# A change to a kernel

A Trainium2 kernel in raw Bass. Each change is traced through the code before it is run; then its result is given, and at the end why.

## The inputs

From the reference program:

~~~python
D_MODEL = 1024
BATCH = 1
SEQ = 256
DEPTH = 2
N_HEADS = 16
HEAD_DIM = D_MODEL // N_HEADS
D_FF = 4 * D_MODEL
N_A_LAYERS = DEPTH // 2
N_B_LAYERS = DEPTH - N_A_LAYERS
MOBA_BLOCK = 256
MOBA_TOPK = 3
MOBA_Q_CHUNK = 16
FOX_Q_BLOCK = 128
RMS_EPS = 1e-6
NEG_INF = -1e30
DEPTH_2 = 1
EXPAND = 2
D_MIX = EXPAND * D_MODEL
D_SSD = D_MIX // 2
D_MLA = D_MIX - D_SSD
SSD_HEAD_DIM = 64
SSD_HEADS = D_SSD // SSD_HEAD_DIM
SSD_GROUPS = 2
SSD_HPG = SSD_HEADS // SSD_GROUPS
SSD_STATE = 128
CONV_WIDTH = 4
CHUNK = 128
MLA_HEADS = 8
QK_NOPE = 64
QK_ROPE = 32
QK_DIM = QK_NOPE + QK_ROPE
V_HEAD = D_MLA // MLA_HEADS
Q_LORA = 384
KV_LORA = 256
ROPE_THETA = 10000.0
Q_BLOCK = 128
D_FF_2 = 2816
N_MOD = 9
EPS = 1e-6
D_CONV = D_SSD + 2 * SSD_GROUPS * SSD_STATE
IN_WIDTHS = (D_SSD, D_SSD, SSD_GROUPS * SSD_STATE, SSD_GROUPS * SSD_STATE,
             SSD_HEADS, Q_LORA, KV_LORA, QK_ROPE)
D_IN_PROJ = sum(IN_WIDTHS)
IN_SPLITS = tuple(int(v) for v in np.cumsum(IN_WIDTHS)[:-1])
def setup_inputs(seed=0):
    out = dict(first_inputs(seed))
    for name, value in second_inputs(seed + 1).items():
        if name != "x":
            out[name + "_2"] = value
    return out
def setup_inputs(seed=0):
    import zlib
    import numpy as np
    out = dict(_drawn_inputs(seed))
    spreads = {}
    factors = {'attn_norm': 8.0,
     'kv_norm': 8.0,
     'mlp_norm': 3.275,
     'final_norm': 2.708,
     'conv_b_2': 7.442,
     'd_skip_2': 7.442,
     'ssd_norm_w_2': 3.302,
     'q_norm_w_2': 8.0,
     'kv_norm_w_2': 3.142,
     'mla_norm_w_2': 3.257,
     'norm_ffn2_2': 3.438}
    for name, (base, spread) in spreads.items():
        noise = np.random.default_rng([zlib.crc32(name.encode()), seed]).standard_normal(out[name].shape)
        drawn = base * np.exp(spread * noise) if base else spread * noise
        out[name] = __import__('jax').numpy.asarray(drawn.astype(out[name].dtype))
    for name, factor in factors.items():
        out[name] = (out[name] * factor).astype(out[name].dtype)
    return out
~~~

## The kernel

This version passes the check below. Parts that the changes do not touch are left out, as marked.

~~~python
import itertools
from contextlib import ExitStack
import numpy as np
import concourse.bass as bass
from concourse import mybir
ALU = mybir.AluOpType
ACT = mybir.ActivationFunctionType
AX_X = mybir.AxisListType.X
F32 = mybir.dt.float32
F32R = mybir.dt.float32r
I32 = mybir.dt.int32
U32 = mybir.dt.uint32
P = 128
S = 256
TT = S // P
D = 1024
CT = D // P
H = 16
DH = D // H
# ... lines 20 to 29 left out
NEG = -1e30
EPS = 1e-6
SEG = S + P
# ... lines 33 to 50 left out
N_FFN = 3 * F2 // AW
U_TAIL = U_FFN1 + N_FFN
U_X = [U_TAIL + k for k in (4, 5, 6, 9, 11, 13)]
U_UQ = U_TAIL + 7
U_KV = [U_TAIL + 10, U_TAIL + 12]
U_Z = U_TAIL + 14
# ... lines 57 to 62 left out
MLP_BODY = 3
# ... lines 64 to 96 left out
def build(nc, t_in, out):
    g = t_in
    with ExitStack() as ctx:
        def sb(name, shape, dt=F32):
            return ctx.enter_context(nc.sbuf_tensor(name, shape, dt))
        def sem(name):
            return ctx.enter_context(nc.semaphore(name))
# ... lines 104 to 111 left out
        hh = sb("hh", [P, MLP_BODY, 2, S], F32R)
        hl = sb("hl", [P, MLP_BODY, 2, S], F32R)
        work = sb("work", [P, 6 * SEG])
        stage = sb("stage", [P, 11264])
# ... lines 116 to 124 stand in the diff
        wf = sb("wf", [P, CT, H])
        wfh = sb("wfh", [P, CT, H], F32R)
        wfl = sb("wfl", [P, CT, H], F32R)
# ... lines 128 to 131 left out
        sums = sb("sums", [P, 8])
# ... lines 133 to 137 left out
        rinv = sb("rinv", [P, TT, H])
        aexp = sb("aexp", [P, H])
        sm = sb("sm", [P, 8, TT * H])
        rowc = sb("rowc", [P, SEG], F32R)
        rowf = sb("rowf", [P, SEG])
        selr = sb("selr", [P, H], F32R)
        selq = sb("selq", [P, H], F32R)
        trig = sb("trig", [P, 4, 2 * TT * 16])
        posi = sb("posi", [P, TT], I32)
        afold = sb("afold", [P, (ADA0 + ADA1) * 32])
        place = sb("place", [P, 32 + 2 * 96])
        ps = ctx.enter_context(nc.psum_tensor("ps", [P, 8, 512], F32))
        ah, al = a2[:, :, 0], a2[:, :, 1]
        wflat = work[:]
        hr = wflat[:, 0:512]
        hs = wflat[:, 512:1024]
        tb = wflat[:, 0:2 * SEG].rearrange("p (b n) -> p b n", b=2)
        pb = wflat[:, 2 * SEG:4 * SEG].rearrange("p (b n) -> p b n", b=2)
        pt = wflat[:, 4 * SEG:6 * SEG].rearrange("p (b n) -> p b n", b=2)
        pt4 = xn[:].rearrange("p t n -> p (t n)")[:, 0:4 * SEG].rearrange("p (b n) -> p b n", b=4)
# ... lines 158 to 161 left out
        bias = ([st[:, 2048 + SEG * q:2048 + SEG * q + SEG] for q in range(5)]
                + [st[:, 8192 + SEG * q:8192 + SEG * q + SEG] for q in range(5)]
                + [wflat[:, SEG * q:SEG * q + SEG] for q in (0, 1, 4)]
                + [st[:, 10240 + SEG * q:10240 + SEG * q + SEG] for q in range(2)]
                + [wflat[:, SEG * 5:SEG * 6]])
# ... lines 167 to 179 left out
        cb = st[:, 8192:8192 + 2 * SEG].rearrange("p (g n) -> p g n", g=2)
        sq_scratch = st[:, 9216:10240].rearrange("p (t n) -> p t n", t=TT)
        bc = nB[:].rearrange("p (c n) -> p c n", c=4)
        p_low, p_full = wflat[:, 1024:1536], wflat[:, 1536:2048]
        tmp2 = wflat[:, 1024:2048].rearrange("p (b n) -> p b n", b=2)
        rope = wflat[:, 1024:2048].rearrange("p (k n) -> p k n", k=4)
        rB = gB[:, 0:S]
        g_low, g_full, u_low, u_full = (st[:, 4096 + 512 * k:4608 + 512 * k] for k in range(4))
        fscr = st[:, 0:4096].rearrange("p (k n) -> p k n", k=8)
        nac = sm[:, 7, :].rearrange("p (t h) -> p t h", t=TT)
        def conv_buf(u):
            return wflat[:, 512 * (u % 2):512 * (u % 2) + 512].rearrange("p (q n) -> p q n", q=2)
        def conv_w(tap, c):
            j = COL_B["conv_w_2"] + 12 * tap + c
            return vB[:, j:j + 1]
# ... lines 195 to 197 left out
        w_used = sem("w_used")
# ... lines 199 to 203 left out
        ident_done = sem("ident_done")
# ... lines 205 to 208 left out
        const = sem("const")
# ... lines 210 to 232 left out
        dstep = sem("dstep")
# ... lines 234 to 293 left out
        row_f = sem("row_f")
        crow_hi = sem("crow_hi")
        crow_done = sem("crow_done")
        wf_hi = sem("wf_hi")
        wf_done = sem("wf_done")
        sel_done = sem("sel_done")
# ... lines 300 to 321 left out
        mq_tok = sem("mq_tok")
        conv0 = sem("conv0")
        conv_acc = sem("conv_acc")
        conv_out = sem("conv_out")
# ... lines 326 to 331 stand in the diff
        row_ps = sem("row_ps")
        dec_exp = sem("dec_exp")
        dec_m = sem("dec_m")
        y_done = sem("y_done")
        y_added = sem("y_added")
        y_ready = sem("y_ready")
        ssd_sq = sem("ssd_sq")
        mla_sq = sem("mla_sq")
# ... lines 340 to 362 left out
        def bank(b, n=512):
            return ps[:, b, 0:n]
# ... lines 365 to 370 left out
        TOK_END = [U_ATT0 + U_V + 4, U_ATT1 + U_V + 4, U_TAIL + 4]
# ... lines 372 to 375 left out
        RES_END = [U_MLP0, U_ATT1, U_MLP1, U_FFN1, U_TAIL, U_FFN2, U_END]
# ... lines 377 to 380 left out
        def outer_blocks(o):
            return o.rearrange("p (k n) -> p k n", k=3)[:, 0:3:2]
        def unit_size(n):
            if U_TAIL <= n < U_TAIL + 4:
# ... lines 385 to 400 left out
        def _(sp):
# ... lines 402 to 482 left out
            d_units(U_TAIL, win, 0, 4, slice(TAIL0, TAIL0 + TAILW))
# ... lines 484 to 509 left out
        def _(pool):
            G = nc.gpsimd
            n = [0]
            def link(ins):
                n[0] += 1
                ins.then_inc(pstep, 1)
                pool.wait_ge(pstep, n[0])
            def add_mask(tile):
                return G.tensor_tensor(outer_blocks(tile), outer_blocks(tile),
# ... lines 519 to 538 stand in the diff
                        allow_small_or_imprecise_dtypes=True))
            link(G.iota(base[:, P:SEG], pattern=[[1, S]], base=0, channel_multiplier=0,
                        allow_small_or_imprecise_dtypes=True))
            link(add_mask(base))
            for h in range(H):
# ... lines 544 to 546 left out
                G.tensor_scalar(bias[h], base, slope * DH ** 0.5, None, ALU.mult).then_inc(bias_done, 1)
            pool.wait_ge(bias_done, H)
            link(G.memset(place[:], 0.0))
            link(G.tensor_copy(place[:, 96:128], ident[:, 0:32]))
            for q in range(1, 3):
                link(G.tensor_tensor(place[:, 96:128], place[:, 96:128], ident[:, 32 * q:32 * q + 32], ALU.add))
            G.tensor_tensor(place[:, 96:128], place[:, 96:128], ident[:, 96:128], ALU.add).then_inc(place_done, 1)
# ... lines 554 to 561 left out
                with pool.Fori(b0 + 1, b0 + count) as b:
                    for c in range(CT):
                        fetch(b, c, b * CT + (c - ADA_RING + 1))
            pool.wait_ge(pv_done, H)
# ... lines 566 to 571 stand in the diff
            done = [0]
            def split(n, s, size=UNIT):
                act.wait_ge(w_landed[s], landed(n, s))
                if not isinstance(n, int) or n >= RING:
                    act.wait_ge(w_used, used(n))
                A.activation(whi[:, s, 0:size], raw[:, s, 0:size], ACT.Copy).then_inc(w_hi, 1)
# ... lines 578 to 591 left out
            def spare_split(size=UNIT):
# ... lines 593 to 595 left out
                A.activation(bhf[:, 0:size], raw[:, s, 0:size], ACT.Copy).then_inc(w_hi, 1)
                done[0] += 1
            def split_half(v, first_done):
# ... lines 599 to 604 left out
                A.activation(whi[:, s, cols], raw[:, s, cols], ACT.Copy).then_inc(w_hi if v else first_done, 1)
                done[0] += v
            def square(j):
                for t in range(TT):
# ... lines 609 to 612 left out
                    A.activation(xn[:, t], x[:, t], ACT.Square, accum_out=sums[:, t:t + 1]).then_inc(sq_done, 1)
            def gained(stage_name, dst, gain, shift=None, npairs=4, bank_of=TBANK, ntiles=CT, first=0):
                for j in range(first, npairs):
# ... lines 616 to 619 left out
                    for q in range(n):
# ... lines 621 to 623 left out
                        if shift is None:
                            ins = A.activation(dst[:, c], src, ACT.Copy, scale=gain(c))
                        else:
                            if j >= 2 and q == 0:
                                act.wait_ge(in_ready, PAIR0[stage_name] + j - 1)
                            ins = A.activation(tmp2[:, j % 2, q * S + n0:(q + 1) * S], src, ACT.Identity, scale=gain(c),
                                               bias=shift(c))
                    ins.then_inc(in_hi, 1)
            def scale_rows(idx):
                act.wait_ge(r_ready, idx + 1)
                A.activation(xn[:, 1], x[:, 1], ACT.Copy, scale=newt[:, 2, 1:2]).then_inc(xn1_done, 1)
            def gate_copy(k, factor):
                act.wait_ge(gate_ps, k + 1)
                A.activation(gB[:], banks(0, D), ACT.Copy, scale=factor).then_inc(gate_done, 1)
            def part_squares(b, t):
                for v in range(2):
                    cols = slice(512 * v, 512 * v + 512)
                    ins = part_square(b, t, v)
                    if b == 0:
                        act.wait_ge(xg_part, 2 * t + v + 1)
                        ins = A.activation(fscr[:, 4 + 2 * t + v], xn[:, t, cols], ACT.Square, scale=D ** -0.5,
                                           accum_out=sums[:, 4 + 2 * t + v:5 + 2 * t + v])
# ... lines 646 to 649 left out
            def root_table():
                A.activation(newt[:, 4, 3:4], ident[:, 0:1], ACT.Sqrt)
            def half_gained(gain, shift):
                act.wait_ge(half_tr, 1)
                for c in range(2):
                    ins = A.activation(tmp2[:, 0, c * S:c * S + P], ps[:, TBANK[0], c * S:c * S + P], ACT.Identity,
                                       scale=gain(c), bias=shift(c))
                ins.then_inc(half_hi, 1)
            def part_square(b, t, v):
                cols = slice(512 * v, 512 * v + 512)
                act.wait_ge(x_part, 4 * b + 2 * t + v + 1)
                return A.activation(fscr[:, 2 * t + v] if b == 0 else xn[:, t, cols], x[:, t, cols], ACT.Square,
                                    scale=D ** -0.5, accum_out=sums[:, 2 * t + v:2 * t + v + 1])
            def entry(stage_name, gain, shift):
                b, k = PART[stage_name], ENTRY[stage_name]
                def squares(v):
                    cols = slice(512 * v, 512 * v + 512)
                    ins = part_square(b, 1, v)
                    if b == 0:
                        act.wait_ge(xg_part, 3 + v)
                        ins = A.activation(fscr[:, 6 + v], xn[:, 1, cols], ACT.Square, scale=D ** -0.5,
                                           accum_out=sums[:, 6 + v:7 + v])
                    return ins
                def half_gained(t):
                    for c0, c1 in HALF_GROUPS[t][1 - t:]:
# ... lines 675 to 678 left out
                        for c in range(c0, c1):
                            ins = A.activation(tmp2[:, c // 4, (c % 4) * P:(c % 4 + 1) * P],
                                               ps[:, HALF_BANK[t][c // 4], (c % 4) * P:(c % 4 + 1) * P], ACT.Identity,
                                               scale=gain(c), bias=shift(c))
# ... lines 683 to 704 left out
            def first_h(k, t):
                act.wait_ge(h_half_T, 2 * k + t + 1)
                A.activation(hh[:, 0, :, t * P:(t + 1) * P], by_c(ps[:, 2 + t, 0:S]),
                             ACT.Copy).then_inc(h_hi if t else h_half_hi, 1)
# ... lines 709 to 723 left out
            def plain(h0, j, dst):
                act.wait_ge(pv_done, h0 + 4 * (j + 1))
                A.activation(dst, by_c(bank(4 + j % 2)), ACT.Copy).then_inc(in_hi, 1)
# ... lines 727 to 735 left out
            def p_copy(hg, h):
# ... lines 737 to 739 left out
                A.activation(pt[:, h % 2], bank(2 + h % 2, SEG), ACT.Copy).then_inc(p_copied, 1)
            def w_copy(hg, h):
# ... lines 742 to 744 left out
                A.activation(pt4[:, h % 4], bank(2 + h % 2, SEG), ACT.Copy).then_inc(p_copied, 1)
# ... lines 746 to 764 left out
            def kv_copy(half):
# ... lines 766 to 769 left out
                A.activation(vm[:, 0].rearrange("p (h n) -> p h n", h=HM)[:, 4 * half:4 * half + 4],
                             src[:, :, NOPE:192], ACT.Copy).then_inc(mq_tok, 1)
# ... lines 772 to 799 left out
            def tok_copy(idx, b0, dst):
                act.wait_ge(w_used, TOK_END[idx])
                act.wait_ge(r_ready, idx + 1)
                A.activation(dst, banks(b0, dst.shape[1]), ACT.Copy, scale=newt[:, 2, 0:1]).then_inc(tok_copied, 1)
            def chunk(cs, used_units, b, silu, buf, between=None):
# ... lines 805 to 809 left out
                if silu:
                    A.activation(hr, bank(b), ACT.Silu).then_inc(gated, 1)
# ... lines 812 to 814 left out
                    A.activation(hh[:, buf].rearrange("p c n -> p (c n)"), hs, ACT.Copy).then_inc(h_hi, 1)
                else:
                    A.activation(hr, bank(b), ACT.Relu).then_inc(gated, 1)
                    act.wait_ge(gated, cs1)
                    A.activation(hh[:, buf].rearrange("p c n -> p (c n)"), hr, ACT.Square).then_inc(h_hi, 1)
            def gated_chunk(cs, k, gate_used, buf, between=None):
                act.wait_ge(w_used, gate_used)
                A.activation(by_c(g_low), both(6, 1), ACT.Copy).then_inc(g_copied, 1)
# ... lines 823 to 827 left out
                A.activation(by_c(u_low), both(4, 1), ACT.Copy).then_inc(u_copied, 1)
                act.wait_ge(h_sq, cs + 1)
                A.activation(hh[:, buf].rearrange("p c n -> p (c n)"), hs, ACT.Copy).then_inc(h_hi, 1)
            def plain_chunk(cs, k, used_units, buf):
                act.wait_ge(w_used, used_units)
                A.activation(by_c(p_low), both(5, 1), ACT.Copy).then_inc(p_copied_low, 1)
# ... lines 834 to 841 left out
                A.activation(hh[:, buf].rearrange("p c n -> p (c n)"), hs, ACT.Copy).then_inc(h_hi, 1)
# ... lines 843 to 907 left out
            act.wait_ge(ident_done, 1)
# ... lines 909 to 912 left out
            A.activation(whi[:, 0, 0:1024], raw[:, 0, 0:1024], ACT.Copy).then_inc(first_hi, 1)
            gained("attn0", ah, col(vA, COL_A, "attn_norm"), first=2)
            act.wait_ge(w_landed[0], 16)
            A.activation(whi[:, 0, 1024:UNIT], raw[:, 0, 1024:UNIT], ACT.Copy).then_inc(w_hi, 1)
# ... lines 917 to 932 left out
            A.activation(wfh[:], wf[:], ACT.Copy).then_inc(wf_hi, 1)
# ... lines 934 to 946 left out
            A.activation(sm[:, 2], sm[:, 1], ACT.Exp).then_inc(sp_exp, 1)
# ... lines 948 to 950 left out
            act.wait_ge(row_f, 1)
            for r0 in (0, 64):
                ins = A.activation(rowc[r0:r0 + H], rowf[0:H], ACT.Copy)
# ... lines 954 to 970 left out
            splits(U_TAIL + 5)
            act.wait_ge(w_used, TOK_END[2])
            A.activation(tail[:, 0], banks(0, TAILW), ACT.Copy).then_inc(tail_act, 1)
            act.wait_ge(tail_act, 1)
            act.wait_ge(tail_dve, 1)
            for t in range(TT):
                A.activation(xn[:, t, 0:QL], tail[:, t, CQ0:CQ0 + QL], ACT.Square, accum_out=sums[:, t:t + 1])
                ins = A.activation(xn[:, t, QL:QL + KVL], tail[:, t, CKV0:CKV0 + KVL], ACT.Square,
                                   accum_out=sums[:, 2 + t:3 + t])
# ... lines 980 to 982 left out
            A.activation(sm[:, 2], sm[:, 1], ACT.Exp).then_inc(sp_exp, 1)
            A.activation(aexp[:], hb[:, 2], ACT.Exp).then_inc(al_exp, 1)
# ... lines 985 to 998 left out
            A.activation(qtok[:, 0], banks(0, 768), ACT.Copy).then_inc(mq_tok, 1)
# ... lines 1000 to 1015 left out
            A.activation(xs[:, 0], banks(0, D), ACT.Copy).then_inc(xs_tok, 1)
# ... lines 1017 to 1021 left out
            for b in range(4):
                ins = A.activation(qTm[0:QK, 2 * b:2 * b + 2], ps[0:QK, b].rearrange("p (h n) -> p h n", h=2), ACT.Copy)
# ... lines 1024 to 1026 left out
            for k, (lo, hi) in enumerate(O_PARTS):
                if k:
                    act.wait_ge(mla_sq, k)
                for t in range(TT):
                    act.wait_ge(o_ready, 2 * k + t + 1)
                    ins = A.activation(sq_scratch[:, t, 0:(hi - lo) * VH], xn[:, t, lo * VH:hi * VH], ACT.Square,
# ... lines 1033 to 1039 stand in the diff
                act.wait_ge(tr_done, TR0["mla"] + c // 2 + 1)
                w = COL_A["mla_norm_w_2"] + c
                ins = A.activation(bh[:, c], ps[:, MLA_BANK[c // 2], (c % 2) * S:(c % 2 + 1) * S], ACT.Copy,
# ... lines 1043 to 1045 left out
            act.wait_ge(ac_done, 1)
            for h in range(H):
                act.wait_ge(row_ps, h + 1)
                if h >= 2:
# ... lines 1050 to 1056 stand in the diff
            act.wait_ge(z_raw, 2)
            A.activation(z[:, :, 512:D], z[:, :, 512:D], ACT.Silu).then_inc(z_done, 1)
            for t in range(TT):
                act.wait_ge(y_ready, t + 1)
                for gr in range(2):
                    ins = A.activation(xn[:, t, 512 * gr:512 * gr + 512], xs[:, t, 512 * gr:512 * gr + 512],
                                       ACT.Square, accum_out=sums[:, 2 * t + gr:2 * t + gr + 1])
# ... lines 1064 to 1073 left out
            for t in range(TT):
# ... lines 1075 to 1078 left out
                A.activation(x[:, t, 0:512], hs if t == 0 else hr, ACT.Copy, scale=newt[:, 2, t:t + 1]).then_inc(out_act, 1)
# ... lines 1080 to 1082 left out
        def _(dve):
# ... lines 1084 to 1086 left out
            def link(ins):
                n[0] += 1
                ins.then_inc(dstep, 1)
                dve.wait_ge(dstep, n[0])
            def split(u, s, size=UNIT):
# ... lines 1092 to 1095 left out
                V.tensor_tensor(wlo[:, s, 0:size], raw[:, s, 0:size], whi[:, s, 0:size].bitcast(F32),
                                ALU.subtract).then_inc(w_lo, 1)
# ... lines 1098 to 1101 left out
            def spare_split(size=UNIT):
                n = done[0]
                dve.wait_ge(w_hi, n + 1)
                V.tensor_tensor(blf[:, 0:size], raw[:, slot(n), 0:size], bhf[:, 0:size].bitcast(F32),
                                ALU.subtract).then_inc(w_lo, 1)
                done[0] += 1
            def up_split(k, v):
# ... lines 1109 to 1115 left out
                V.tensor_tensor(wlo[:, s, cols], raw[:, s, cols], whi[:, s, cols].bitcast(F32),
                                ALU.subtract).then_inc(w_lo if v else up_lo, 1)
                done[0] += v
            norms = [0]
            def rstd(cols, width, ready=None):
                m = newt[:, 0, 0:cols]
                link(V.tensor_scalar(m, sums[:, 0:cols], 1.0 / width, EPS, ALU.mult, ALU.add))
# ... lines 1123 to 1150 left out
            def gained(stage_name, hi, lo, gain, shift=None, npairs=4, bank_of=TBANK, ntiles=CT, first=0):
                for j in range(first, npairs):
# ... lines 1153 to 1155 left out
                    elif shift is None:
                        for q in range(min(2, ntiles - 2 * j)):
                            c = 2 * j + q
                            src = ps[:, bank_of[j], q * S:(q + 1) * S]
                            ins = V.scalar_tensor_tensor(lo[:, c], src, gain(c), hi[:, c].bitcast(F32),
                                                         ALU.mult, ALU.subtract)
                    else:
                        link(V.tensor_copy(hi[:, 2 * j:2 * j + 2], by_c(tmp2[:, j % 2])))
                        ins = V.tensor_tensor(lo[:, 2 * j:2 * j + 2], by_c(tmp2[:, j % 2]),
                                              hi[:, 2 * j:2 * j + 2].bitcast(F32), ALU.subtract)
                    ins.then_inc(in_ready, 1)
            def token_group(e, t, i):
# ... lines 1168 to 1171 left out
                V.tensor_tensor(al[:, c0:c1, tt], half_view(c0, c1), ah[:, c0:c1, tt].bitcast(F32),
                                ALU.subtract).then_inc(half_ready, 1)
            def gained_group(e, gain, shift):
# ... lines 1175 to 1182 left out
                V.tensor_tensor(al[:, c0:c1, 0:P], half_view(c0, c1), ah[:, c0:c1, 0:P].bitcast(F32),
                                ALU.subtract).then_inc(half_ready, 1)
# ... lines 1185 to 1205 left out
            def plain(stage_name, j, hi, lo):
                dve.wait_ge(in_hi, PAIR0[stage_name] + j + 1)
                V.tensor_tensor(lo, by_c(bank(4 + j % 2)), hi.bitcast(F32), ALU.subtract).then_inc(in_ready, 1)
            def qk_copy(n0, m):
                dve.wait_ge(w_used, n0 + QK_POS[m] + 1)
                dst, quad = (qx if m % 2 else kx), m // 2
                V.tensor_tensor(dst[:, 2 * quad:2 * quad + 2], by_c(bank(QK_BANK[m])),
                                rB.unsqueeze(1).to_broadcast([P, 2, S]), ALU.mult).then_inc(qk_copied, 1)
# ... lines 1214 to 1308 left out
            def residual(idx, t, v):
# ... lines 1310 to 1314 left out
                V.tensor_tensor(xv, xv, bank(WO_BANK[t][v]), ALU.add).then_inc(x_ready if v else x_half, 1)
# ... lines 1316 to 1421 left out
            def chunk(cs, b, silu, buf, between=None):
# ... lines 1423 to 1425 left out
                if silu:
                    V.tensor_tensor(hs, hr, bank(b + 1), ALU.mult).then_inc(h_sq, 1)
# ... lines 1428 to 1433 left out
                V.tensor_tensor(flat(hl[:, buf]), hs, flat(hh[:, buf]).bitcast(F32), ALU.subtract).then_inc(h_ready, 1)
            def gated_chunk(cs, k, buf, between=None):
# ... lines 1436 to 1447 left out
                V.tensor_tensor(flat(hl[:, buf]), hs, flat(hh[:, buf]).bitcast(F32), ALU.subtract).then_inc(h_ready, 1)
            def mlp(n0, c0, b0, nb):
                k0 = 0 if n0 == U_MLP0 else CH1 - 2
                def first_body():
# ... lines 1452 to 1454 left out
                    V.tensor_tensor(wlo[:, s, 0:half], raw[:, s, 0:half], whi[:, s, 0:half].bitcast(F32),
                                    ALU.subtract).then_inc(down_lo, 1)
                    V.tensor_tensor(wlo[:, s, half:UNIT], raw[:, s, half:UNIT], whi[:, s, half:UNIT].bitcast(F32),
                                    ALU.subtract).then_inc(w_lo, 1)
                    split(n0 + 3, slot(n0 + 3))
                    k = 0
                    for j in range(1, MLP_BODY):
# ... lines 1462 to 1468 left out
                        V.tensor_tensor(flat(hl[:, j]), hs, flat(hh[:, j]).bitcast(F32), ALU.subtract).then_inc(h_ready, 1)
# ... lines 1470 to 1477 left out
                def body(i, with_ada=True):
                    k = 0
                    late = isinstance(i, int) and i == 1
                    for j in range(MLP_BODY):
# ... lines 1482 to 1491 left out
                        V.tensor_tensor(flat(hl[:, j]), hs, flat(hh[:, j]).bitcast(F32), ALU.subtract).then_inc(h_ready, 1)
# ... lines 1493 to 1578 left out
            def log1p(k):
# ... lines 1580 to 1582 left out
                link(V.scalar_tensor_tensor(sm[:, 1], sm[:, 3], -1.0, sm[:, 2], ALU.add, ALU.subtract))
                link(V.reciprocal(sm[:, 6], sm[:, 3]))
                link(V.tensor_tensor(sm[:, 1], sm[:, 1], sm[:, 6], ALU.mult))
                dve.wait_ge(sp_ln, k)
# ... lines 1587 to 1593 stand in the diff
                return lambda c: vA[:, COL_A[name] + off + c:COL_A[name] + off + c + 1]
            na = COL_A["mlp_norm"]
            dve.wait_ge(rows_T, 1)
            V.tensor_copy(vA[:, 0:na], bank(1, na)).then_inc(vecs, 1)
# ... lines 1598 to 1600 left out
            V.tensor_tensor(wlo[:, 0, 0:1024], raw[:, 0, 0:1024], whi[:, 0, 0:1024].bitcast(F32),
                            ALU.subtract).then_inc(first_lo, 1)
            gained("attn0", ah, al, gcol("attn_norm"), first=2)
            dve.wait_ge(w_hi, 1)
            V.tensor_tensor(wlo[:, 0, 1024:UNIT], raw[:, 0, 1024:UNIT], whi[:, 0, 1024:UNIT].bitcast(F32),
                            ALU.subtract).then_inc(w_lo, 1)
# ... lines 1607 to 1622 left out
            V.tensor_tensor(wfl[:], wf[:], wfh[:].bitcast(F32), ALU.subtract).then_inc(wf_done, 1)
            link(V.tensor_tensor(selr[:], ident[:, 0:H], ident[:, 32:32 + H], ALU.add))
            link(V.tensor_tensor(selq[:], selr[:].bitcast(F32), ident[:, 64:64 + H], ALU.add))
            V.tensor_tensor(selq[:], selq[:].bitcast(F32), ident[:, 96:96 + H], ALU.add).then_inc(sel_done, 1)
            dve.wait_ge(const, 1)
# ... lines 1628 to 1641 left out
            V.tensor_tensor(rowf[0:H, 0:S], ps[0:H, 3, 0:S], rB[0:H], ALU.mult).then_inc(f_copied, 1)
# ... lines 1643 to 1645 left out
            link(V.tensor_tensor(by_t(sm[:, 0]), by_t(bank(3, TT * H)), hb[:, 0:1].to_broadcast([P, TT, H]), ALU.add))
            V.scalar_tensor_tensor(sm[:, 1], sm[:, 0], -1.0, sm[:, 0], ALU.mult, ALU.min).then_inc(sp_in, 1)
            log1p(1)
            V.scalar_tensor_tensor(sm[:, 5], sm[:, 0], 0.0, sm[:, 4], ALU.min, ALU.subtract).then_inc(lf_done, 1)
# ... lines 1650 to 1654 left out
            V.tensor_scalar(rowf[0:H, 0:P], ps[0:H, 3, 0:P], -(DH ** 0.5), None, ALU.mult)
            V.tensor_scalar(rowf[0:H, P:SEG], ps[0:H, 3, 0:S], -(DH ** 0.5), None, ALU.mult).then_inc(row_f, 1)
            dve.wait_ge(gate_hi, 1)
            for r0 in (0, 64):
                ins = V.tensor_tensor(rowc[r0 + 32:r0 + 32 + H], rowf[0:H], rowc[0:H].bitcast(F32), ALU.subtract)
# ... lines 1660 to 1678 left out
            splits(U_TAIL + 1)
            gained("mix", ah, al, *mod(1))
            splits(U_TAIL + 5)
# ... lines 1682 to 1685 left out
            link(V.tensor_tensor(by_t(sm[:, 0]), tail[:, :, DT0:DT0 + H], hb[:, 1:2].to_broadcast([P, TT, H]), ALU.add))
            V.scalar_tensor_tensor(sm[:, 1], sm[:, 0], -1.0, sm[:, 0], ALU.mult, ALU.min).then_inc(sp_in, 1)
            dve.wait_ge(lat_sq, 1)
            link(V.tensor_scalar(sums[:, 0:2], sums[:, 0:2], KVL / QL, None, ALU.mult))
# ... lines 1690 to 1713 left out
            for t in range(TT):
                q1, q2 = qt4[:, t, :, NOPE:NOPE + 16], qt4[:, t, :, NOPE + 16:QK]
                w4 = [rope[:, k, P * t:P * t + P].rearrange("p (h j) -> p h j", h=HM) for k in range(4)]
                for k, (u, w) in enumerate(((q1, 1), (q2, 0), (q2, 1), (q1, 0))):
                    ins = V.tensor_tensor(w4[k], u, sc[:, w, t:t + 1].to_broadcast([P, HM, 16]), ALU.mult)
                link(ins)
                V.tensor_tensor(q1, w4[0], w4[1], ALU.subtract)
# ... lines 1721 to 1738 left out
            link(V.scalar_tensor_tensor(sm[:, 1], sm[:, 3], -1.0, sm[:, 2], ALU.add, ALU.subtract))
# ... lines 1740 to 1742 left out
            link(V.tensor_tensor(sm[:, 4], sm[:, 4], sm[:, 1], ALU.subtract))
            link(V.scalar_tensor_tensor(sm[:, 5], sm[:, 0], 0.0, sm[:, 4], ALU.max, ALU.add))
            dve.wait_ge(al_exp, 1)
            V.scalar_tensor_tensor(by_t(sm[:, 6]), by_t(sm[:, 5]), -1.0,
                                   aexp[:].unsqueeze(1).to_broadcast([P, TT, H]), ALU.mult, ALU.mult).then_inc(ssd_in, 1)
# ... lines 1748 to 1753 left out
            for t in range(TT):
                wide = [a[:, t:t + 1].to_broadcast([P, HM, 16]) for a in r4]
                V.tensor_tensor(kt4[:, t, :, NOPE:NOPE + 16], wide[0], wide[1], ALU.subtract)
# ... lines 1757 to 1773 left out
            for t in range(TT):
                ins = V.tensor_tensor(by_head(xdt[:, t]), by_head(xs[:, t]),
                                      by_t(sm[:, 5])[:, t].unsqueeze(2).to_broadcast([P, H, DH]), ALU.mult)
            ins.then_inc(xdt_done, 1)
            dve.wait_ge(xdt_done, 1)
            for t in range(TT):
                ins = V.tensor_tensor(by_head(xs[:, t]), by_head(xs[:, t]),
                                hb[:, 3].unsqueeze(2).to_broadcast([P, H, DH]), ALU.mult)
            link(ins)
# ... lines 1783 to 1802 stand in the diff
            gate_copy(1, 1.0)
            def add_in(t, v):
                cols = slice(512 * v, 512 * v + 512)
                V.tensor_tensor(xs[:, t, cols], xs[:, t, cols], bank(Y_BANK[v][t]), ALU.add).then_inc(y_added, 1)
# ... lines 1807 to 1810 left out
            def mla_low(c):
                dve.wait_ge(in_hi, PAIR0["mla"] + c // 2 + 1)
                ins = V.scalar_tensor_tensor(bl[:, c], ps[:, MLA_BANK[c // 2], (c % 2) * S:(c % 2 + 1) * S],
# ... lines 1814 to 1824 stand in the diff
                    add_in((h - 10) // 2, 0)
            splits(U_OUT + 2)
            dve.wait_ge(z_done, 1)
            for t in range(TT):
# ... lines 1829 to 1836 left out
            for t in range(TT):
                for gr in range(2):
                    half = xs[:, t, 512 * gr:512 * gr + 512]
                    ins = V.tensor_scalar(half, half, r[:, 2 * t + gr:2 * t + gr + 1], None, ALU.mult)
# ... lines 1841 to 1864 left out
        def _(pe):
# ... lines 1866 to 2082 left out
            def mla_heads(h0):
# ... lines 2084 to 2090 left out
                def values(h):
# ... lines 2092 to 2106 left out
                    T.matmul(o[1], pth[:, S:SEG], v[1], start=False, stop=True).then_inc(pv_done, 1)
# ... lines 2108 to 2122 left out
            def block_heads(n0, h0, att, stage_name, qh, ql):
                def scores(h):
# ... lines 2125 to 2134 left out
                    for odd in range(2):
                        head_score(h + odd, slice(P, SEG), slice(0, S), not att, True).then_inc(scored, 1)
# ... lines 2137 to 2145 left out
                def values(h):
# ... lines 2147 to 2156 left out
                    for o, w, v in pair:
                        T.matmul(o[:, P:S], v[1], w[:, S:SEG], start=False, stop=True).then_inc(pv_done, 1)
                def fill(h):
# ... lines 2160 to 2364 left out
            pe.wait_ge(ident_done, 1)
# ... lines 2366 to 2369 left out
            T.transpose(ps[:, 1, 0:na], rows[0:na, 0, :], ident[0:na, 0:na]).then_inc(rows_T, 1)
# ... lines 2371 to 2373 left out
            for m in range(3):
                if m == 2:
                    pe.wait_ge(const, 1)
# ... lines 2377 to 2379 left out
                    T.transpose(ps[:, 4, P:P + NB], rows[0:NB, 1, :], ident[0:NB, 0:NB]).then_inc(rows_T, 1)
# ... lines 2381 to 2405 left out
            for u in range(3):
                if u == 2:
# ... lines 2408 to 2410 left out
                    T.matmul(ps[0:H, 3, P:S], lf[:, 1], cum[:, 0:P], start=False, stop=True).then_inc(crow_ps, 1)
                d_unit(U_ATT1 + U_V + u, slot(U_ATT1 + U_V + u), 4, 2, D, ah, al, 2 * u, u == 0, False)
            pe.wait_ge(gate_lo, 1)
            pe.wait_ge(sel_done, 1)
# ... lines 2415 to 2429 left out
            def mix_T(t, cs, ready=None):
                for c in cs:
# ... lines 2432 to 2434 left out
                    ins = T.transpose(o, xn[:, t, c * P:(c + 1) * P], ident[:])
# ... lines 2436 to 2443 left out
            unit_wait(U_TAIL)
# ... lines 2445 to 2449 left out
            for u in range(1, 4):
                d_unit(U_TAIL + u, slot(U_TAIL + u), 0, 2, TAILW, ah, al, 2 * u, False, u == 3, "mix")
# ... lines 2452 to 2469 left out
            def heads_T(src):
                for h in range(HM):
                    for t in range(TT):
                        ins = T.transpose(ps[0:QK, h // 2, (h % 2) * S + t * P:(h % 2) * S + (t + 1) * P],
                                          src[:, t, h * QK:(h + 1) * QK], ident[:])
# ... lines 2475 to 2496 left out
            for t in range(TT):
                for c in range(CT):
                    ins = T.transpose(ps[:, 2 * t + c // 4, (c % 4) * P:(c % 4 + 1) * P],
                                      xsT[:, c, t * P:(t + 1) * P], ident[:])
# ... lines 2501 to 2512 left out
            z_part(2, 0, bank(4), True, False)
            z_part(2, 1, bank(5), True, True).then_inc(w_used, 1)
# ... lines 2515 to 2518 left out
            z_part(3, 0, bank(4), False, True).then_inc(z_half, 1)
# ... lines 2520 to 2522 left out
            T.matmul(ps[:, 2, 0:H], cum[:, 0:P], a[:, 0], start=True, stop=True)
            T.matmul(ps[:, 2, H:2 * H], cum[:, P:S], a[:, 0], start=True, stop=False)
            T.matmul(ps[:, 2, H:2 * H], cum[:, 0:P], a[:, 1], start=False, stop=True)
            T.matmul(ps[0:H, 3, 0:S], a[:, 0], cum[:], start=True, stop=False)
            T.matmul(ps[0:H, 3, P:S], a[:, 1], cum[:, 0:P], start=False, stop=True).then_inc(ac_ps, 1)
            pe.wait_ge(conv_out, 6)
            for gr in range(2):
                b_g, c_g = bc[:, gr], bc[:, 2 + gr]
                T.matmul(ps[:, gr, 0:S], b_g[:, 0:P], c_g, start=True, stop=True)
                ins = T.matmul(ps[:, gr, S:SEG], b_g[:, P:S], c_g[:, P:S], start=True, stop=True)
            ins.then_inc(cb_ps, 1)
            pe.wait_ge(o_ready, 4)
# ... lines 2535 to 2548 stand in the diff
            pe.wait_ge(row_f, 2)
            pe.wait_ge(z_raw, 2)
            transposes(xn, [(mla_done, 1), (mla_act, 1)], MLA_BANK)
            pe.wait_ge(xdt_done, 1)
            for h in range(H):
                if h + 2 < H:
                    decay_rows(h + 2)
                pe.wait_ge(dec_m, h + 1)
# ... lines 2557 to 2561 left out
                cols = slice(hc * DH, (hc + 1) * DH)
                m_, v = pb[:, h % 2], [xdt[:, t, h * DH:(h + 1) * DH] for t in range(TT)]
                T.matmul(ps[:, Y_BANK[half][0], cols], m_[:, 0:P], v[0], start=True, stop=True)
                T.matmul(ps[:, Y_BANK[half][1], cols], m_[:, P:S], v[0], start=True, stop=False)
                T.matmul(ps[:, Y_BANK[half][1], cols], m_[:, S:SEG], v[1], start=False, stop=True).then_inc(y_done, 1)
# ... lines 2567 to 2597 left out
~~~

## The check

Each version is built for the chip and then run in the instruction-level simulator with its race detector on. The run must end, and the outputs must be finite and agree with the reference within bounds. A version can fail by a data race, a semaphore race, a deadlock, NaN or inf, wrong values, a read of memory that it has not written, or a refusal by the build. The simulator fills memory that was never written with NaN and refuses most reads of bytes that still belong to an earlier tile.

## Change 1, to the kernel above

~~~diff
--- before.py
+++ after.py
@@ -116,9 +116,7 @@
         gB = sb("gB", [P, D])
         nB = sb("nB", [P, D])
         ident = sb("ident", [P, P])
-        identr = sb("identr", [P, P], F32R)
         maskv = sb("maskv", [P, S])
-        maskt = sb("maskt", [P, P], F32R)
         cum = sb("cum", [P, S])
         vA = sb("vA", [P, NA])
         vB = sb("vB", [P, NB])
@@ -326,6 +324,7 @@
         xs_T = sem("xs_T")
         xs_tok = sem("xs_tok")
         cb_ps = sem("cb_ps")
+        cb_copied = sem("cb_copied")
         cb_done = sem("cb_done")
         ac_ps = sem("ac_ps")
         ac_done = sem("ac_done")
@@ -519,20 +518,17 @@
                                        maskv[:, P:S].unsqueeze(1).to_broadcast([P, 2, P]), ALU.add)
             link(G.memset(ident[:], 0.0))
             link(G.memset(cum[:], 1.0))
-            link(G.affine_select(out=ident[:], in_=ident[:], compare_op=ALU.not_equal, fill=1.0, base=0,
-                                 pattern=[[-1, P]], channel_multiplier=1))
-            G.tensor_copy(identr[:], ident[:]).then_inc(ident_done, 1)
+            G.affine_select(out=ident[:], in_=ident[:], compare_op=ALU.not_equal, fill=1.0, base=0,
+                            pattern=[[-1, P]], channel_multiplier=1).then_inc(ident_done, 1)
+            pool.wait_ge(ident_done, 1)
             link(G.affine_select(out=cum[:, 0:P], in_=cum[:, 0:P], compare_op=ALU.is_ge, fill=0.0, base=0,
                                  pattern=[[1, P]], channel_multiplier=-1))
             link(G.memset(work[:, 0:P], 0.0))
             link(G.affine_select(out=work[:, P:2 * P], in_=work[:, 0:P], compare_op=ALU.is_ge, fill=NEG, base=0,
                                  pattern=[[-1, P]], channel_multiplier=1))
-            link(G.affine_select(out=work[:, 2 * P:3 * P], in_=work[:, 0:P], compare_op=ALU.is_ge, fill=NEG, base=0,
-                                 pattern=[[1, P]], channel_multiplier=-1))
             G.memset(rowc[:].bitcast(F32), 0.0)
             G.memset(maskv[:, 0:P], 0.0)
-            G.tensor_copy(maskv[:, P:S], work[:, P:2 * P])
-            G.tensor_copy(maskt[:], work[:, 2 * P:3 * P]).then_inc(const, 1)
+            G.tensor_copy(maskv[:, P:S], work[:, P:2 * P]).then_inc(const, 1)
             pool.wait_ge(const, 1)
             base = bias[H - 1]
             link(G.iota(base[:, 0:P], pattern=[[1, P]], base=0, channel_multiplier=0,
@@ -566,6 +562,10 @@
             fetch_part(0, ADA0)
             pool.wait_ge(pv_done, 2 * H)
             fetch_part(ADA0, ADA1)
+            pool.wait_ge(cb_copied, 1)
+            for gr in range(2):
+                G.tensor_tensor(outer_blocks(cb[:, gr]), outer_blocks(cb[:, gr]),
+                                cum[:, 0:P].unsqueeze(1).to_broadcast([P, 2, P]), ALU.mult).then_inc(cb_done, 1)
         @block.scalar
         def _(act):
             A = nc.scalar
@@ -1033,7 +1033,11 @@
                                        accum_out=sums[:, 2 * k + t:2 * k + t + 1])
                 ins.then_inc(mla_sq, 1)
             act.wait_ge(row_f, 2)
-            A.activation(rowc[0:H], rowf[0:H], ACT.Copy).then_inc(crow_hi, 1)
+            A.activation(rowc[0:H, 0:S], rowf[0:H, 0:S], ACT.Copy).then_inc(crow_hi, 1)
+            act.wait_ge(cb_ps, 1)
+            for gr in range(2):
+                ins = A.activation(cb[:, gr], bank(gr, SEG), ACT.Copy)
+            ins.then_inc(cb_copied, 1)
             act.wait_ge(r_ready, 3)
             A.activation(xn[:, 1], xn[:, 1], ACT.Copy, scale=newt[:, 2, 1:2]).then_inc(mla_act, 1)
             def mla_gain(c):
@@ -1050,7 +1054,7 @@
                     act.wait_ge(dec_m, h - 1)
                 b = h % 2
                 A.activation(tb[:, b, 0:S], bank(b, S), ACT.Exp, bias=nac[:, 0, h:h + 1])
-                A.activation(tb[:, b, S:SEG], ps[:, b, S:SEG], ACT.Exp, bias=nac[:, 1, h:h + 1]).then_inc(dec_exp, 1)
+                A.activation(tb[:, b, S:SEG], ps[:, b, P:S], ACT.Exp, bias=nac[:, 1, h:h + 1]).then_inc(dec_exp, 1)
                 if h in GAIN_HEAD:
                     mla_gain(GAIN_HEAD.index(h))
             splits(U_OUT + 2)
@@ -1587,7 +1591,8 @@
                 link(V.tensor_tensor(sm[:, 4], sm[:, 4], sm[:, 1], ALU.subtract))
             def rows_lo(k):
                 dve.wait_ge(crow_hi, k)
-                V.tensor_tensor(rowc[32:32 + H], rowf[0:H], rowc[0:H].bitcast(F32), ALU.subtract).then_inc(crow_done, 1)
+                V.tensor_tensor(rowc[32:32 + H, 0:S], rowf[0:H, 0:S], rowc[0:H, 0:S].bitcast(F32),
+                                ALU.subtract).then_inc(crow_done, 1)
             def by_t(ap):
                 return ap.rearrange("p (t n) -> p t n", t=TT)
             def gcol(name, off=0):
@@ -1783,20 +1788,17 @@
             splits(U_OUT)
             mla_heads(2 * H, QK ** -0.5)
             dve.wait_ge(ac_ps, 1)
-            V.tensor_copy(rowf[0:H, 0:S], ps[0:H, 3, 0:S])
-            V.tensor_copy(rowf[0:H, S:SEG], ps[0:H, 3, P:S]).then_inc(row_f, 1)
+            V.tensor_copy(rowf[0:H, 0:S], ps[0:H, 3, 0:S]).then_inc(row_f, 1)
             V.tensor_scalar(sm[:, 7], bank(2, TT * H), -1.0, None, ALU.mult).then_inc(ac_done, 1)
             dve.wait_ge(mla_sq, 2)
             link(V.tensor_tensor(sums[:, 0:2], sums[:, 0:2], sums[:, 2:4], ALU.add))
             dve.wait_ge(mla_sq, 3)
-            link(V.tensor_tensor(sums[:, 0:2], sums[:, 0:2], sums[:, 4:6], ALU.add))
+            V.tensor_tensor(sums[:, 0:2], sums[:, 0:2], sums[:, 4:6], ALU.add).then_inc(dstep, 1)
+            n[0] += 1
+            rows_lo(1)
+            dve.wait_ge(dstep, n[0])
             r = rstd(2, D, r_ready)
             V.tensor_scalar(xn[:, 0], xn[:, 0], r[:, 0:1], None, ALU.mult).then_inc(mla_done, 1)
-            rows_lo(1)
-            dve.wait_ge(cb_ps, 1)
-            for gr in range(2):
-                ins = V.tensor_copy(cb[:, gr], bank(gr, SEG))
-            ins.then_inc(cb_done, 1)
             dve.wait_ge(w_used, U_Z + 4)
             dve.wait_ge(z_raw, 1)
             V.tensor_tensor(z[:, 1, 512:D], z[:, 1, 512:D], bank(4), ALU.add).then_inc(z_raw, 1)
@@ -1814,11 +1816,13 @@
                                              gcol("mla_norm_w_2")(c), bh[:, c].bitcast(F32), ALU.mult, ALU.subtract)
                 if c % 2:
                     ins.then_inc(in_ready, 1)
+            dve.wait_ge(cb_done, 2)
             for h in range(H):
                 dve.wait_ge(dec_exp, h + 1)
                 if h >= 2:
                     dve.wait_ge(y_done, h - 1)
-                V.tensor_tensor(pb[:, h % 2], tb[:, h % 2], cb[:, h // CT], ALU.mult).then_inc(dec_m, 1)
+                V.scalar_tensor_tensor(pb[:, h % 2], tb[:, h % 2], 1.0, cb[:, h // CT], ALU.min,
+                                       ALU.mult).then_inc(dec_m, 1)
                 if h in LOW_HEAD:
                     mla_low(LOW_HEAD.index(h))
                 if h in (10, 12):
@@ -2535,14 +2539,12 @@
             z_part(3, 1, bank(4), True, True).then_inc(w_used, 1)
             gate_rows(1, (5, 6))
             pe.wait_ge(crow_done, 1)
-            pe.wait_ge(cb_done, 1)
+            pe.wait_ge(cb_copied, 1)
             pe.wait_ge(sel_done, 1)
             def decay_rows(h):
                 if h >= 2:
                     pe.wait_ge(dec_exp, h - 1)
-                o = bank(h % 2, SEG)
-                T.matmul(o, selr[:, h:h + 1].to_broadcast([P, P]), rowc[:], start=True, stop=False)
-                T.matmul(outer_blocks(o), identr[:], maskt[:].unsqueeze(1).to_broadcast([P, 2, P]), start=False,
+                T.matmul(bank(h % 2, S), selr[:, h:h + 1].to_broadcast([P, P]), rowc[:, 0:S], start=True,
                          stop=True).then_inc(row_ps, 1)
             for h in range(2):
                 decay_rows(h)
~~~

### Trace

1. The hunks, in the diff's order.
- Buffers: `identr` and `maskt` are removed.
- Semaphore `cb_copied` is new.
- Pool start: `ident_done` moves onto the `affine_select` of `ident`, and `const` moves onto the `maskv` copy. The `work[:, 2P:3P]` mask is gone.
- Pool end: it waits `cb_copied` 1, then multiplies blocks 0 and 2 of `cb[:, gr]` by `cum[:, 0:P]`, with one `cb_done` increment each.
- ACT: the `rowc` copy is narrowed to 0:S. It waits `cb_ps`, copies banks 0 and 1 into `cb`, and increments `cb_copied`.
- ACT: the second exp reads `ps[:, b, P:S]`.
- DVE: `rows_lo` is narrowed. The `rowf[S:SEG]` copy is gone, `rows_lo(1)` moves ahead of `rstd`, and the `cb` copy is gone.
- DVE head loop: it waits `cb_done` 2 and uses min 1.0, then mult.
- PE: it waits `cb_copied` instead of `cb_done`, and one matmul of N=256 replaces two.

2. Does the early Pool chain still order its links? `ident` is memset under a link, the select increments `ident_done`, and `pool.wait_ge(ident_done, 1)` follows. `pstep` is not incremented there and `n` is not advanced, so the later links stay consistent. The next select on `cum` comes after its linked memset of ones. `maskv[:, P:S]` reads `work[:, P:2P]`, which was linked. `base = bias[H - 1]` is `wflat[:, 1920:2304]`, away from the removed 256:384. Other readers of `identr` or `maskt` would be in left-out lines; none is printed.

3. Is the mask the same one? The old `maskt` kept 0 where column minus partition is at least 0, else NEG. `cum[:, 0:P]` has pattern +1, multiplier -1 and `is_ge`, so it holds 1 where column ≥ partition and 0 elsewhere. `outer_blocks` takes blocks 0 and 2 of three 128-wide blocks, the same diagonal blocks. Block 1 (source tile 0, target tile 1) stays unmasked in both versions.

4. Do the exponents match? The old `rowf[S:SEG]` was `ps[0:H, 3, P:S]`, and `rowf[P:S]` holds those same columns. Reading `ps[:, b, P:S]` with `nac[:, 1]` therefore gives ac_i − ac_j for tile 1. `bank(h % 2, S)` is written on 0:256, and ACT reads 0:256 and 128:256, all written. `selr` sums ident columns 0..15 and 32..47, so it picks the hi row h and the lo row 32+h. Both were refreshed on 0:S. Rows 64 and up get weight 0 and hold finite old values.

5. Can the missing NEG produce NaN? Below the diagonal, ac_i − ac_j is positive and may be large, since `sm[:, 6]` is −dt·`aexp`. Exp may reach +inf. The DVE op computes min(inf, 1.0) = 1, then times a `cb` entry that is 0 there: 0. Order matters, and `ALU.min, ALU.mult` applies min first. Kept entries have exponent at most 0, so the clamp changes only rounding above 1. An inf can sit in `tb` itself, but its only printed reader in this loop is that clamp. NaN would need an infinite row or bias, and both are finite sums.

6. Who orders `cb`? ACT writes both groups after `cb_ps` 1, and the second copy carries `cb_copied`. ACT is strict FIFO, so the first copy precedes it. Pool waits 1 and multiplies in place on disjoint groups. Each op reads its own elements on its own partitions, so no core reads another core's partitions. `cb_done` reaches 2 only after both. DVE waits 2 before head 0, and block 1 is covered through the same chain. `cum` was written by Pool long before.

7. Does ACT's write to `st[:, 8192:8960]` meet an older tenant? `sq_scratch` is 9216:10240 and disjoint. ACT has passed every `o_ready` wait of `O_PARTS`, and `row_f` 2 also places it behind DVE's work through the `rowf` copy. The DVE operations formerly ahead of the copy (sums, `rstd`, `xn[:, 0]`, `rows_lo`) touch no stage bytes in their printed operands. PE reads of an older tenant are ahead of `cb_ps` if issued before those matmuls. Some of the other views are in left-out lines.

8. Banks 0 and 1: PE wrote them and signalled `cb_ps`. ACT reads them, and PE's `decay_rows(0)` and `(1)` wait `cb_copied` 1. Between them PE uses bank 4 and banks 5 and 6. Head 2 writes bank 0 after `dec_exp` 1, head 3 writes bank 1 after 2, and head 15 waits 14. ACT at head 2 waits `row_ps` 3 and `dec_m` 1 before reusing `tb[:, 0]`. DVE at head 2 waits `y_done` 1 before `pb[:, 0]`; at head 15 it waits 14. The bank and buffer rotation holds.

9. What did the old `cb_done` wait also give PE? It put PE behind DVE's reads of banks 2 and 3. `crow_done` comes from `rows_lo`, issued after both reads on DVE's strict FIFO queue. The `xn` transposes also keep their `mla_done` and `mla_act` waits. `tb` (0:768 of `work`) is first written by ACT after `row_ps` 1, behind `crow_done`. DVE work after `rows_lo` and before the loop (`rstd`, `xn`, `z`, `gB`) does not use `tb`.

10. The moved `rows_lo(1)`: the sums add increments `dstep` and `n` advances. `rows_lo` waits `crow_hi` 1 and touches only `rowc` and `rowf`. Then `wait_ge(dstep, n[0])` stands before `rstd` reads `sums`. The count is that of a link, and nothing increments `dstep` between. The subtract's two inputs both start at partition 0, so no quadrant mismatch exists between SBUF inputs.

11. Is there a cycle? ACT gives `crow_hi` before waiting `cb_ps`, so DVE passes `rows_lo`. PE issues the cb matmuls after `conv_out` 6 and before `o_ready` 4, `crow_done` or `mla_done`. The old ACT could not run its decay exps without `cb_ps` either. The only ACT work newly behind it is the `xn[:, 1]` scaling, needed by transposes later than `cb_ps`. Pool reaches its wait after `fetch_part(ADA0, ADA1)`, whose ring waits are left out. The modulation it feeds is used at `gained("mix", ...)`, earlier than this point, so Pool should be free. DVE's `cb_done` wait does not hold up ACT's copy.

12. Legality: Pool's operands are all SBUF; ACT reads PSUM and writes F32 SBUF. The scalar_tensor_tensor has SBUF inputs starting at partition 0 and an immediate. The matmul takes F32R operands into 256 fp32 columns of one bank. Space shrinks.

13. Forecast: no fault is found. The riskiest new access is the DVE read of `cb` after two engines wrote it, and `dve.wait_ge(cb_done, 2)` closes it. The overflow risk is closed by min before mult. What remains is hidden stage tenants, hidden users of the removed tiles, and any objection to an intermediate inf in `tb`. The version is expected to pass.

Verdict before the run: it passes the check (chance of passing: 84 in 100).

### Result

The version produced NaN or inf.

~~~text
NonfiniteError: dt.float32@ps_set+128:[[4096, 128], [1, 128]]_acted has 74 nonfinite elements, 0.45166015625%
~~~

## Trying a fix

The message names an ACT result from `ps` at offset 128, 128 partitions by 128 columns, with 74 nonfinite elements, 0.45166015625% of 16384. That is `ACT.Exp` on `ps[:, b, P:S]` with `b` 0, an even head. Change 1 dropped the `maskt` matmul, so a column before its partition keeps the positive exponent ac_i − ac_j, and fp32 exp overflows above about 88. Step 5 trusted `ALU.min`, but that runs on DVE only after ACT has produced inf. The repair must bound the exponent before `Exp`. The first exp has the same unmasked diagonal block and needs it too. ACT can form relu(ac_j − ac_i) and exponentiate its negative, without restoring the PE mask or adding a DVE round trip; `sm[:, 7]` must then hold positive sums.

~~~diff
--- before.py
+++ after.py
@@ -185,5 +185,5 @@
         g_low, g_full, u_low, u_full = (st[:, 4096 + 512 * k:4608 + 512 * k] for k in range(4))
         fscr = st[:, 0:4096].rearrange("p (k n) -> p k n", k=8)
-        nac = sm[:, 7, :].rearrange("p (t h) -> p t h", t=TT)
+        ac_bias = sm[:, 7, :].rearrange("p (t h) -> p t h", t=TT)
         def conv_buf(u):
             return wflat[:, 512 * (u % 2):512 * (u % 2) + 512].rearrange("p (q n) -> p q n", q=2)
@@ -330,4 +330,5 @@
         ac_done = sem("ac_done")
         row_ps = sem("row_ps")
+        dec_gap = sem("dec_gap")
         dec_exp = sem("dec_exp")
         dec_m = sem("dec_m")
@@ -1054,6 +1055,9 @@
                     act.wait_ge(dec_m, h - 1)
                 b = h % 2
-                A.activation(tb[:, b, 0:S], bank(b, S), ACT.Exp, bias=nac[:, 0, h:h + 1])
-                A.activation(tb[:, b, S:SEG], ps[:, b, P:S], ACT.Exp, bias=nac[:, 1, h:h + 1]).then_inc(dec_exp, 1)
+                A.activation(tb[:, b, 0:S], bank(b, S), ACT.Relu, scale=-1.0, bias=ac_bias[:, 0, h:h + 1])
+                A.activation(tb[:, b, S:SEG], ps[:, b, P:S], ACT.Relu, scale=-1.0,
+                             bias=ac_bias[:, 1, h:h + 1]).then_inc(dec_gap, 1)
+                act.wait_ge(dec_gap, h + 1)
+                A.activation(tb[:, b], tb[:, b], ACT.Exp, scale=-1.0).then_inc(dec_exp, 1)
                 if h in GAIN_HEAD:
                     mla_gain(GAIN_HEAD.index(h))
@@ -1790,5 +1794,5 @@
             dve.wait_ge(ac_ps, 1)
             V.tensor_copy(rowf[0:H, 0:S], ps[0:H, 3, 0:S]).then_inc(row_f, 1)
-            V.tensor_scalar(sm[:, 7], bank(2, TT * H), -1.0, None, ALU.mult).then_inc(ac_done, 1)
+            V.tensor_copy(sm[:, 7], bank(2, TT * H)).then_inc(ac_done, 1)
             dve.wait_ge(mla_sq, 2)
             link(V.tensor_tensor(sums[:, 0:2], sums[:, 0:2], sums[:, 2:4], ALU.add))
~~~

`Relu` makes every exponent at most 0 before `Exp`, so neither block can overflow; kept entries keep their value and masked ones stay finite for the zero in `cb`. `dec_gap` orders the in-place exp after both writes, and `dec_exp` still releases the bank last. The risks are one more semaphore, a left-out user of `nac`, and stage tenants or other faults that the overflow hid. They weigh little against the closed overflow. Chance of passing: 85 in 100.

The patched version passed the check.

The run confirms that the bounded exponent ends the nonfinite result and that no later fault follows in the check; it was not run on a chip. The patch cures the overflow and keeps the single PE matmul per head. It adds one ACT pass per head, leaves `ALU.min` almost nothing to do, and holds each bank until `dec_exp`, although its last read ends with `dec_gap`; `decay_rows` could wait on that instead. The "positive sums" named above are the cumulative sums without the sign change; the sums themselves are at most 0, since by step 5 they add up the negative values of `sm[:, 6]`.

## Why change 1 failed

The check names NaN or inf as a failure, and the run shows it applied to the result of one ACT instruction, not only to the outputs. Before the change, the `identr[:], maskt[:]` matmul added NEG in PSUM, so those entries reached `Exp` strongly negative. By the code, min(inf, 1.0)·0 is 0, so a chip would likely give right values even without the patch.

The trace in hindsight. Step 5 went wrong. It derived the event itself, "Exp may reach +inf", then dismissed it because "its only printed reader in this loop is that clamp". That argues about the final value, while the run failed on an intermediate result. Step 13 repeats the error in "The overflow risk is closed by min before mult": the minimum comes after the exponential. It left the objection to an intermediate inf as a residual risk instead of ranking it first.

The size of the exponent was never estimated either. The printed `sm[:, 6]` is minus softplus(dt) times `aexp`, summed over up to 127 positions, against a limit near 88.7; an average step of 0.7 is enough.

The bank, buffer and semaphore counts in steps 8 and 10 recount correctly. Steps 6, 7 and 9 rest on the order of one engine's queue for an increment or a wait that stands behind earlier instructions, and no run showed a fault there. A read of what the same engine has just written is another case: the Trainium skill ("VectorE: DVE Perf Modes") warns for VectorE that it is unsafe without a wait. The patched version puts a wait on `dec_gap` between its `Relu` writes and the in-place `Exp`.

To carry over. When a mask added before an exponential is replaced by a clamp and a zero multiply after it, bound the exponent of the masked entries against about 88.7. An inf in the intermediate already fails a check that forbids inf on the way, even if the later arithmetic removes it.
